# A change to a kernel

A Trainium2 kernel in Tile. Each change is traced through the code before it is run; then its result is given, and at the end why.

## The inputs

From the reference program:

~~~python
D_MODEL = 1024
BATCH = 1
SEQ = 1024
DEPTH = 2
CHUNK = 64
Q_BLOCK = 128
N_MIXERS = 2
HEAD_DIM = 128
N_MEM = 256
MEM_HEADS = 4
MEM_WIDTH = MEM_HEADS * HEAD_DIM
MIX_WIDTH = 2 * D_MODEL
CONV_WIDTH = MIX_WIDTH - MEM_WIDTH
CONV_KERNEL = 31
ATT_HEADS = (MIX_WIDTH - MEM_WIDTH) // HEAD_DIM
ATT_WIDTH = ATT_HEADS * HEAD_DIM
IDX_HEADS = 8
IDX_DIM = 64
TOPK_MAX = 256
ALPHA = (2 * DEPTH) ** 0.25
BETA = (8 * DEPTH) ** -0.25
LN_EPS = 1e-5
NEG = -1e30
A_SIZES = (2 * CONV_WIDTH, MEM_WIDTH, MIX_WIDTH)
B_SIZES = (ATT_WIDTH, HEAD_DIM, HEAD_DIM, IDX_HEADS * IDX_DIM, IDX_DIM, IDX_HEADS, MEM_WIDTH, MIX_WIDTH)
A_IN = sum(A_SIZES)
B_IN = sum(B_SIZES)
kernel_name = "hybrid_conformer_conv_dsa_memory_deepnorm"
_drawn_inputs = setup_inputs
def setup_inputs(seed: int = 0) -> dict:
    key = jax.random.key(seed)
    ks = jax.random.split(key, 24)
    n_a = (DEPTH + 1) // 2
    n_b = DEPTH // 2
    nrm = lambda k, shape, s: jax.random.normal(k, shape, jnp.float32) * s
    return {
        "x": nrm(ks[0], (BATCH, SEQ, D_MODEL), 1.0),
        "mem": nrm(ks[1], (BATCH, N_MEM, D_MODEL), 1.0),
        "mem_ln_g": 1.0 + nrm(ks[2], (D_MODEL,), 0.05),
        "mem_ln_b": nrm(ks[3], (D_MODEL,), 0.01),
        "a_w_in": nrm(ks[4], (n_a, D_MODEL, A_IN), D_MODEL ** -0.5),
        "a_conv_w": nrm(ks[5], (n_a, CONV_KERNEL, CONV_WIDTH), CONV_KERNEL ** -0.5),
        "a_conv_b": nrm(ks[6], (n_a, CONV_WIDTH), 0.01),
        "a_ln_g": 1.0 + nrm(ks[7], (n_a, CONV_WIDTH), 0.05),
        "a_ln_b": nrm(ks[8], (n_a, CONV_WIDTH), 0.01),
        "a_w_mkv": nrm(ks[9], (n_a, D_MODEL, 2 * MEM_WIDTH), D_MODEL ** -0.5),
        "a_w_out": nrm(ks[10], (n_a, MIX_WIDTH, D_MODEL), BETA * MIX_WIDTH ** -0.5),
        "a_post_g": 1.0 + nrm(ks[11], (n_a, D_MODEL), 0.05),
        "a_post_b": nrm(ks[12], (n_a, D_MODEL), 0.01),
        "b_w_in": nrm(ks[13], (n_b, D_MODEL, B_IN), D_MODEL ** -0.5),
        "b_w_mkv": nrm(ks[14], (n_b, D_MODEL, 2 * MEM_WIDTH), D_MODEL ** -0.5),
        "b_w_out": nrm(ks[15], (n_b, MIX_WIDTH, D_MODEL), BETA * MIX_WIDTH ** -0.5),
        "b_post_g": 1.0 + nrm(ks[16], (n_b, D_MODEL), 0.05),
        "b_post_b": nrm(ks[17], (n_b, D_MODEL), 0.01),
    }
def setup_inputs(seed=0):
    import zlib
    import numpy as np
    out = dict(_drawn_inputs(seed))
    spreads = {}
    factors = {'mem': 3.37,
     'mem_ln_g': 8.0,
     'mem_ln_b': 8.0,
     'a_conv_b': 8.0,
     'a_ln_g': 5.429,
     'a_ln_b': 23.798,
     'a_w_mkv': 3.966,
     'a_post_b': 4.281,
     'b_w_mkv': 5.126,
     'b_post_b': 5.761}
    for name, (base, spread) in spreads.items():
        noise = np.random.default_rng([zlib.crc32(name.encode()), seed]).standard_normal(out[name].shape)
        drawn = base * np.exp(spread * noise) if base else spread * noise
        out[name] = __import__('jax').numpy.asarray(drawn.astype(out[name].dtype))
    for name, factor in factors.items():
        out[name] = (out[name] * factor).astype(out[name].dtype)
    return out
~~~

## The kernel

This version passes the check below.

~~~python
import math
from contextlib import ExitStack
import concourse.bass as bass
import concourse.tile as tile
from concourse import mybir
from concourse.masks import make_identity
from concourse._compat import with_exitstack
F32 = mybir.dt.float32
F32R = mybir.dt.float32r
I32 = mybir.dt.int32
BF16 = mybir.dt.bfloat16
AF = mybir.ActivationFunctionType
OP = mybir.AluOpType
AX = mybir.AxisListType
PSUM = bass.MemoryType.PSUM
P = 128
T = 1024
D = 1024
KD = D // P
NMEM = 256
CONV_CH = 1536
NCONV = CONV_CH // P
TAPS = 31
MEM_HEADS = 4
ATT_HEADS = 12
IDX_HEADS = 8
IDX_DIM = 64
TOPK = 256
NB = T // P
ALPHA = 4 ** 0.25
LN_EPS = 1e-5
SCALE = P ** -0.5
BIG = 3.0e33
NEG = -1e30
A_QM = 3072
A_GATE = 3584
B_K = 1536
B_V = 1664
B_QI = 1792
B_KI = 2304
B_QM = 2376
B_GATE = 2888
SLOPES = [2.0 ** -(i + 1) for i in range(8)] + [2.0 ** -((2 * i + 1) / 2) for i in range(4)]
@with_exitstack
def trunk(ctx, tc, x, mem, mem_g, mem_b, a_w_in, conv_w, conv_b, ln_g, ln_b,
          a_w_mkv, a_w_out, a_pg, a_pb, b_w_in, b_w_mkv, b_w_out, b_pg, b_pb, out, dbg=None):
    nc = tc.nc
    dbg = dbg or {}
    def pool(name, side="left", **kw):
        return tc.tile_pool(name=name, bufs=1, side=side, reuse_waits="tile", **kw)
    const = ctx.enter_context(tc.tile_pool(name="const", bufs=1))
    xt = ctx.enter_context(tc.tile_pool(name="xt", bufs=1))
    wp = ctx.enter_context(tc.tile_pool(name="wp", bufs=1))
    small = ctx.enter_context(tc.tile_pool(name="small", bufs=4))
    ps = ctx.enter_context(tc.tile_pool(name="ps", bufs=1, space=PSUM))
    def low(n):
        return tc.high_priority(offset=-n)
    ident = const.tile([P, P], F32, name="ident")
    make_identity(nc, ident)
    ones = const.tile([P, P], F32, name="ones")
    nc.gpsimd.memset(ones, 1.0)
    eps = const.tile([P, 1], F32, name="eps")
    nc.gpsimd.memset(eps, LN_EPS)
    NR = TAPS + 5
    chan = const.tile([P, NCONV, NR], F32, name="chan")
    xhi = xt.tile([P, KD, T], F32R, name="xhi")
    xlo = xt.tile([P, KD, T], F32R, name="xlo")
    cnt = [0]
    def uid():
        cnt[0] += 1
        return cnt[0]
    def psum():
        return ps.tile([P, 512], F32, tag="pj", bufs=2, name=f"pj{uid()}")
    def psum_t():
        return ps.tile([P, 512], F32, tag="pt", bufs=2, name=f"pt{uid()}")
    def split_w(src3, shape):
        n = uid()
        raw = wp.tile(shape, F32, tag="wraw", bufs=4, name=f"wr{n}")
        nc.sync.dma_start(raw, src3)
        hi = wp.tile(shape, F32R, tag="whi", bufs=6, name=f"wh{n}")
        lo = wp.tile(shape, F32R, tag="wlo", bufs=6, name=f"wl{n}")
        nc.scalar.activation(hi, raw, AF.Copy)
        nc.gpsimd.tensor_tensor(lo, raw, hi.bitcast(F32), op=OP.subtract)
        return hi, lo
    def load_cols(w, c0, n=P):
        res = []
        for g in range(2):
            res.append(split_w(w[g * 512:(g + 1) * 512, c0:c0 + n].rearrange("(k p) c -> p k c", p=P), [P, 4, n]))
        return res
    def project(pieces, mhi, mlo, c0, n, o):
        for k in range(KD):
            hi, lo = pieces[k // 4]
            wh, wl = hi[:, k % 4, :], lo[:, k % 4, :]
            xh, xl = mhi[:, k, c0:c0 + n], mlo[:, k, c0:c0 + n]
            nc.tensor.matmul(o, wh, xh, start=(k == 0), stop=False)
            nc.tensor.matmul(o, wh, xl, start=False, stop=False)
            nc.tensor.matmul(o, wl, xh, start=False, stop=(k == KD - 1))
    def split_ps(hi, lo, src):
        nc.scalar.activation(hi, src, AF.Copy)
        nc.vector.tensor_tensor(lo, src, hi.bitcast(F32), op=OP.subtract)
    def split_sb(hi, lo, src):
        nc.scalar.activation(hi, src, AF.Copy)
        nc.gpsimd.tensor_tensor(lo, src, hi.bitcast(F32), op=OP.subtract)
    def ln_stats(src):
        n = uid()
        st = small.tile([P, 2, 6], F32, tag="bnst", name=f"bnst{n}")
        for i in range(2):
            nc.vector.bn_stats(st[:, i, :], src[:, i * 512:(i + 1) * 512])
        mv = small.tile([P, 2], F32, tag="bnmv", name=f"bnmv{n}")
        nc.vector.bn_aggr(mv, st)
        rs = small.tile([P, 1], F32, tag="bnrs", name=f"bnrs{n}")
        nc.scalar.activation(rs, mv[:, 1:2], AF.Sqrt, bias=eps)
        nc.vector.reciprocal(rs, rs)
        nb = small.tile([P, 1], F32, tag="bnnb", name=f"bnnb{n}")
        nc.vector.tensor_scalar(nb, mv[:, 0:1], rs, -1.0, op0=OP.mult, op1=OP.mult)
        return rs, nb
    def layer_norm(dst, src, g, b):
        rs, nb = ln_stats(src)
        nc.scalar.activation(dst, src, AF.Identity, bias=nb, scale=rs)
        nc.gpsimd.tensor_tensor(dst, dst, g, op=OP.mult)
        nc.vector.tensor_tensor(dst, dst, b, op=OP.add)
    def transpose_in(src, hi, lo, t, f=None):
        for g in range(2):
            o = psum_t()
            for j in range(4):
                k = 4 * g + j
                nc.tensor.transpose(o[:, j * P:(j + 1) * P], src[:, k * P:(k + 1) * P], ident)
            dh, dl = hi[:, 4 * g:4 * g + 4, t * P:(t + 1) * P], lo[:, 4 * g:4 * g + 4, t * P:(t + 1) * P]
            split_ps(dh, dl, o.rearrange("p (a b) -> p a b", a=4))
    def dram(name):
        return tc.dram_tile([P, T], F32, name=name)
    SC = {}
    with ExitStack() as actx:
        convp = actx.enter_context(pool("convp"))
        c_sh = convp.tile([P, T], F32, name="c_sh")
        sumd = convp.tile([P, T], F32, name="sumd")
        sumsq = convp.tile([P, T], F32, name="sumsq")
        def co_tile(name):
            return convp.tile([P, T], F32, tag="co", bufs=4, name=name)
        hctx = ExitStack()
        hp = hctx.enter_context(pool("hp"))
        psb = hctx.enter_context(pool("psb", space=PSUM))
        mctx = ExitStack()
        am = mctx.enter_context(pool("am", side="right"))
        for t in range(NB):
            xn = hp.tile([P, T], F32, tag="h", bufs=4, name=f"xn{t}")
            nc.sync.dma_start(xn, x[t * P:(t + 1) * P, :])
            transpose_in(xn, xhi, xlo, t)
        rows = [am.tile([NR, n], F32, tag="sg", bufs=2, name=f"rows{i}") for i, n in enumerate((T, 512))]
        with tc.high_priority(offset=300):
            nc.gpsimd.memset(rows[1][32:, :], 0.0)
            for i, sl in enumerate((slice(0, T), slice(T, CONV_CH))):
                nc.scalar.dma_start(rows[i][:TAPS, :], conv_w[:, sl])
                for j, v in enumerate((conv_b, ln_g, ln_b)):
                    nc.scalar.dma_start(rows[i][TAPS + j:TAPS + j + 1, :], v[sl].unsqueeze(0))
            for j, v in enumerate((mem_g, mem_b)):
                nc.scalar.dma_start(rows[0][TAPS + 3 + j:TAPS + 4 + j, :], v.unsqueeze(0))
        co = psum()
        cv = co[:, :NCONV * NR].rearrange("p (a b) -> p a b", a=NCONV)
        for i in range(NCONV):
            nc.tensor.transpose(cv[:, i, :], rows[i // 8][:, (i % 8) * P:(i % 8 + 1) * P], ident[:NR, :NR])
        nc.vector.tensor_copy(chan, cv)
        mhi = am.tile([P, KD, NMEM], F32R, name="mhi")
        mlo = am.tile([P, KD, NMEM], F32R, name="mlo")
        def mem_prep():
            mn = []
            for t in range(2):
                mt = am.tile([P, T], F32, tag="sg", bufs=2, name=f"mt{t}")
                nc.sync.dma_start(mt, mem[t * P:(t + 1) * P, :])
                rs, nb = ln_stats(mt)
                nc.scalar.activation(mt, mt, AF.Identity, bias=nb, scale=rs)
                mn.append(mt)
            for g in range(4):
                o = psum()
                ov = o.rearrange("p (a b) -> p a b", a=2)
                mf = am.tile([P, 2, NMEM], F32, tag="mp", bufs=1, name=f"mf{g}")
                for j in range(2):
                    k = 2 * g + j
                    for t in range(2):
                        nc.tensor.transpose(ov[:, j, t * P:(t + 1) * P], mn[t][:, k * P:(k + 1) * P], ident)
                    nc.vector.tensor_scalar(mf[:, j, :], ov[:, j, :], chan[:, k, TAPS + 3:TAPS + 4],
                                            chan[:, k, TAPS + 4:TAPS + 5], op0=OP.mult, op1=OP.add)
                split_sb(mhi[:, 2 * g:2 * g + 2, :], mlo[:, 2 * g:2 * g + 2, :], mf)
        def mem_kv(w, h, kv=None, raw=None):
            pc = load_cols(w, h * P)
            o = psum()
            project(pc, mhi, mlo, 0, NMEM, o[:, :NMEM])
            if raw is None:
                split_ps(kv[:, 0:256], kv[:, 512:768], o[:, :NMEM])
            else:
                nc.scalar.activation(raw[:, 0:256], o[:, :NMEM], AF.Copy)
            pc = load_cols(w, 512 + h * P)
            o = psum()
            project(pc, mhi, mlo, 0, NMEM, o[:, :NMEM])
            vt = am.tile([P, NMEM], F32, tag="vt", bufs=1, name=f"vt{uid()}")
            nc.scalar.activation(vt, o[:, :NMEM], AF.Copy)
            o = psum()
            for j in range(2):
                nc.tensor.transpose(o[:, j * P:(j + 1) * P], vt[:, j * P:(j + 1) * P], ident)
            if raw is None:
                split_ps(kv[:, 256:512], kv[:, 768:1024], o[:, :NMEM])
            else:
                nc.scalar.activation(raw[:, 256:512], o[:, :NMEM], AF.Copy)
        def silu_gate(pl, w, c0, dst):
            pc = load_cols(w, c0)
            for hf in range(2):
                o = psum()
                project(pc, xhi, xlo, hf * 512, 512, o)
                nc.scalar.activation(dst[:, hf * 512:(hf + 1) * 512], o, AF.Silu)
        def mem_attn(pl, w_in, qcol, gcol, h, kv, y):
            n = uid()
            sg = pl.tile([P, T], F32, tag="sg", bufs=2, name=f"msg{n}")
            silu_gate(pl, w_in, gcol + CONV_CH + h * P, sg)
            pc = load_cols(w_in, qcol + h * P)
            qh = pl.tile([P, T], F32R, tag="mqh", bufs=1, name=f"mqh{n}")
            ql = pl.tile([P, T], F32R, tag="mql", bufs=1, name=f"mql{n}")
            for hf in range(2):
                o = psum()
                project(pc, xhi, xlo, hf * 512, 512, o)
                split_ps(qh[:, hf * 512:(hf + 1) * 512], ql[:, hf * 512:(hf + 1) * 512], o)
            kh, vh, kl, vl = (kv[:, i * 256:(i + 1) * 256] for i in range(4))
            for hf in range(2):
                pn = pl.tile([P, 4, NMEM], F32, tag="mp", bufs=1, name=f"mp{n}_{hf}")
                mx = small.tile([P, 4], F32, tag="mx", name=f"mx{n}_{hf}")
                sm = small.tile([P, 4], F32, tag="sm", name=f"sm{n}_{hf}")
                for jj in range(2):
                    o = psum_t()
                    ov = o.rearrange("p (a b) -> p a b", a=2)
                    for j in range(2):
                        b = hf * 4 + jj * 2 + j
                        qs = slice(b * P, (b + 1) * P)
                        nc.tensor.matmul(ov[:, j, :], qh[:, qs], kh, start=True, stop=False)
                        nc.tensor.matmul(ov[:, j, :], qh[:, qs], kl, start=False, stop=False)
                        nc.tensor.matmul(ov[:, j, :], ql[:, qs], kh, start=False, stop=True)
                    ms = mx[:, jj * 2:jj * 2 + 2]
                    nc.vector.tensor_reduce(ms, ov, axis=AX.X, op=OP.max)
                    nc.vector.tensor_scalar(ms, ms, -SCALE, None, op0=OP.mult)
                    for j in range(2):
                        i = jj * 2 + j
                        nc.scalar.activation(pn[:, i, :], ov[:, j, :], AF.Exp, bias=mx[:, i:i + 1], scale=SCALE,
                                             accum_out=sm[:, i:i + 1])
                nc.vector.reciprocal(sm, sm)
                for i in range(4):
                    nc.gpsimd.tensor_scalar(pn[:, i, :], pn[:, i, :], sm[:, i:i + 1], 1.0, op0=OP.mult, op1=OP.mult)
                ph = pl.tile([P, 2, 512], F32R, tag="mph", bufs=1, name=f"mph{n}_{hf}")
                plo = pl.tile([P, 2, 512], F32R, tag="mpl", bufs=1, name=f"mpl{n}_{hf}")
                for k in range(2):
                    o = psum_t()
                    for i in range(4):
                        nc.tensor.transpose(o[:, i * P:(i + 1) * P], pn[:, i, k * P:(k + 1) * P], ident)
                    split_ps(ph[:, k, :], plo[:, k, :], o)
                o = psum_t()
                for k in range(2):
                    vs = slice(k * P, (k + 1) * P)
                    nc.tensor.matmul(o, vh[:, vs], ph[:, k, :], start=(k == 0), stop=False)
                    nc.tensor.matmul(o, vh[:, vs], plo[:, k, :], start=False, stop=False)
                    nc.tensor.matmul(o, vl[:, vs], ph[:, k, :], start=False, stop=(k == 1))
                hs = slice(hf * 512, (hf + 1) * 512)
                nc.vector.tensor_tensor(y[:, hs], o, sg[:, hs], op=OP.mult)
        def u_pair(i):
            h = hp.tile([P, T], F32, tag="h", bufs=4, name=f"h{i}")
            pg = load_cols(a_w_in, CONV_CH + i * P)
            pa = load_cols(a_w_in, i * P)
            for hf in range(2):
                og = psum()
                project(pg, xhi, xlo, hf * 512, 512, og)
                sig = hp.tile([P, 512], F32, tag="sig", bufs=2, name=f"sig{i}_{hf}")
                nc.scalar.activation(sig, og, AF.Sigmoid)
                oa = psum()
                project(pa, xhi, xlo, hf * 512, 512, oa)
                nc.vector.tensor_tensor(h[:, hf * 512:(hf + 1) * 512], oa, sig, op=OP.mult)
            return h
        conv_out = [None] * NCONV
        d_dram = [None] * NCONV
        def conv_pair(hs, i0):
            accs = []
            for i, h in zip((i0, i0 + 1), hs):
                acc = psb.tile([P, T], F32, tag="acc", bufs=2, name=f"acc{i}")
                nc.scalar.activation(acc, h, AF.Identity, bias=chan[:, i, TAPS:TAPS + 1], scale=chan[:, i, TAPS - 1:TAPS])
                accs.append(acc)
            for s in range(TAPS - 1, 0, -1):
                for i, h, acc in zip((i0, i0 + 1), hs, accs):
                    w = chan[:, i, TAPS - 1 - s:TAPS - s]
                    if s > 1:
                        dst = acc
                    else:
                        conv_out[i] = dst = co_tile(f"co{i}")
                        nc.scalar.activation(dst[:, 0:1], acc[:, 0:1], AF.Copy)
                    nc.vector.scalar_tensor_tensor(dst[:, s:], h[:, :T - s], w, acc[:, s:], op0=OP.mult, op1=OP.add)
            for i in (i0, i0 + 1):
                conv_stat(i)
        def conv_stat(i):
            d = conv_out[i]
            if i == 0:
                for hf in range(2):
                    o = psum()
                    nc.tensor.matmul(o, ones, d[:, hf * 512:(hf + 1) * 512], start=True, stop=True)
                    nc.scalar.activation(c_sh[:, hf * 512:(hf + 1) * 512], o, AF.Copy, scale=1.0 / P)
            nc.gpsimd.tensor_tensor(d, d, c_sh, op=OP.subtract)
            if i == 0:
                nc.scalar.activation(sumd, d, AF.Copy)
                nc.scalar.activation(sumsq, d, AF.Square)
            else:
                sq = hp.tile([P, T], F32, tag="sq", bufs=1, name=f"sq{i}")
                nc.scalar.activation(sq, d, AF.Square)
                nc.gpsimd.tensor_tensor(sumd, sumd, d, op=OP.add)
                nc.gpsimd.tensor_tensor(sumsq, sumsq, sq, op=OP.add)
            if i < NCONV - 4:
                d_dram[i] = dram(f"d_dram{i}")
                nc.sync.dma_start(d_dram[i], d)
        ymem_dram = [dram(f"yma{h}") for h in range(MEM_HEADS)]
        gate_dram = [dram(f"ga{i}") for i in range(NCONV)]
        kvb_dram = [dram(f"kvb{h}") for h in range(MEM_HEADS)]
        def head_a(h):
            kv = am.tile([P, T], F32R, tag="kv", bufs=1, name=f"kva{h}")
            mem_kv(a_w_mkv, h, kv=kv)
            y = am.tile([P, T], F32, tag="y", bufs=1, name=f"ya{h}")
            mem_attn(am, a_w_in, A_QM, A_GATE, h, kv, y)
            nc.sync.dma_start(ymem_dram[h], y)
        def kv_b(h):
            kr = am.tile([P, 512], F32, tag="mp", bufs=1, name=f"kvr{h}")
            mem_kv(b_w_mkv, h, raw=kr)
            nc.sync.dma_start(kvb_dram[h][:, :512], kr)
        def gate_a(i):
            sg = am.tile([P, T], F32, tag="sg", bufs=2, name=f"ga{i}")
            silu_gate(am, a_w_in, A_GATE + i * P, sg)
            nc.sync.dma_start(gate_dram[i], sg)
        def u_conv(i):
            hs = [u_pair(i), u_pair(i + 1)]
            with low(50000):
                conv_pair(hs, i)
        u_conv(0)
        u_conv(2)
        mem_prep()
        gate_a(0)
        u_conv(4)
        head_a(0)
        u_conv(6)
        head_a(1)
        u_conv(8)
        head_a(2)
        u_conv(10)
        head_a(3)
        for i in range(1, NCONV):
            gate_a(i)
        for h in range(MEM_HEADS):
            kv_b(h)
        mctx.close()
        if "A1" in dbg:
            for i in range(NCONV):
                if d_dram[i] is not None:
                    continue
                nc.sync.dma_start(out[i * 64:i * 64 + 64, :], conv_out[i][:64])
            return
        octx = ExitStack()
        ao = octx.enter_context(pool("ao", side="right"))
        acc = [ao.tile([P, T], F32, name=f"accA{t}") for t in range(NB)]
        def out_group(w_out, k0, yh, yl, acc, t_order, first=None, after=None):
            wts, cur = None, None
            for (hf, t) in t_order:
                if hf != cur:
                    cur = hf
                    wts = [split_w(w_out[(k0 + k) * P:(k0 + k + 1) * P, hf * 512:(hf + 1) * 512], [P, 512])
                           for k in range(4)]
                o = psum()
                tsl = slice(t * P, (t + 1) * P)
                for k in range(4):
                    wh, wl = wts[k]
                    nc.tensor.matmul(o, yh[:, k, tsl], wh, start=(k == 0), stop=False)
                    nc.tensor.matmul(o, yh[:, k, tsl], wl, start=False, stop=False)
                    nc.tensor.matmul(o, yl[:, k, tsl], wh, start=False, stop=(k == 3))
                a = acc[t][:, hf * 512:(hf + 1) * 512]
                if first is not None:
                    xr = first(t, hf)
                    nc.vector.scalar_tensor_tensor(a, xr, ALPHA, o, op0=OP.mult, op1=OP.add)
                else:
                    nc.vector.tensor_tensor(a, o, a, op=OP.add)
                if after is not None:
                    after(t, hf)
        half_major = [(hf, t) for hf in range(2) for t in range(NB)]
        last_order = [(hf, q * 4 + t) for q in range(2) for hf in range(2) for t in range(4)]
        def load_y(pl, src, dh, dl):
            raw = pl.tile([P, T], F32, tag="gt", bufs=2, name=f"yraw{uid()}")
            nc.sync.dma_start(raw, src)
            split_sb(dh, dl, raw)
        for h in range(MEM_HEADS):
            load_y(ao, ymem_dram[h], xhi[:, h, :], xlo[:, h, :])
        def xres(t, hf):
            xr = ao.tile([P, 512], F32, tag="xr", bufs=2, name=f"xr{t}_{hf}")
            nc.sync.dma_start(xr, x[t * P:(t + 1) * P, hf * 512:(hf + 1) * 512])
            return xr
        stp = psum_t()
        for t in range(NB):
            nc.tensor.matmul(stp[:, t:t + 1], sumd[:, t * P:(t + 1) * P], ones[:, 0:1], start=True, stop=True)
            nc.tensor.matmul(stp[:, 8 + t:9 + t], sumsq[:, t * P:(t + 1) * P], ones[:, 0:1], start=True, stop=True)
        stv = small.tile([P, 16], F32, name="stv")
        nc.vector.tensor_scalar(stv, stp[:, :16], 1.0 / CONV_CH, None, op0=OP.mult)
        m2 = small.tile([P, 8], F32, name="m2")
        nc.vector.tensor_tensor(m2, stv[:, 0:8], stv[:, 0:8], op=OP.mult)
        nc.vector.tensor_tensor(stv[:, 8:16], stv[:, 8:16], m2, op=OP.subtract)
        nc.scalar.activation(stv[:, 8:16], stv[:, 8:16], AF.Sqrt, bias=eps)
        nc.vector.reciprocal(stv[:, 8:16], stv[:, 8:16])
        bc = [sumd, sumsq]
        for q in range(2):
            for g in range(2):
                dgt = ao.tile([P, 4, P], F32, tag="xr", bufs=2, name=f"dg{q}_{g}")
                o = psum_t()
                for j in range(4):
                    t = q * 8 + g * 4 + j
                    nc.vector.tensor_scalar(dgt[:, j, :], ident, stv[:, t:t + 1], None, op0=OP.mult)
                nc.tensor.matmul(o, ones, dgt.rearrange("p a b -> p (a b)"), start=True, stop=True)
                nc.scalar.activation(bc[q][:, g * 512:(g + 1) * 512], o, AF.Copy)
        mean_b, rstd_b = bc
        out_group(a_w_out, 12, xhi[:, 0:4, :], xlo[:, 0:4, :], acc, half_major, first=xres)
        def conv_y(i, dh, dl):
            if d_dram[i] is not None:
                d = co_tile(f"dr{i}")
                nc.sync.dma_start(d, d_dram[i])
            else:
                d = conv_out[i]
            gt = ao.tile([P, T], F32, tag="gt", bufs=2, name=f"gt{i}")
            nc.sync.dma_start(gt, gate_dram[i])
            nc.vector.tensor_tensor(d, d, mean_b, op=OP.subtract)
            nc.vector.tensor_tensor(d, d, rstd_b, op=OP.mult)
            nc.scalar.activation(d, d, AF.Silu, bias=chan[:, i, TAPS + 2:TAPS + 3], scale=chan[:, i, TAPS + 1:TAPS + 2])
            nc.vector.tensor_tensor(d, d, gt, op=OP.mult)
            split_sb(dh, dl, d)
        hctx.close()
        yy = octx.enter_context(pool("yy"))
        yhi = yy.tile([P, 4, T], F32R, name="yhi")
        ylo = yy.tile([P, 4, T], F32R, name="ylo")
        groups = [([8, 9, 10, 11], xhi[:, 4:8, :], xlo[:, 4:8, :]), ([0, 1, 2, 3], xhi[:, 0:4, :], xlo[:, 0:4, :]),
                  ([4, 5, 6, 7], yhi, ylo)]
        for ids, yh, yl in groups[:2]:
            for j, i in enumerate(ids):
                conv_y(i, yh[:, j, :], yl[:, j, :])
            out_group(a_w_out, ids[0], yh, yl, acc, half_major)
        ids, yh, yl = groups[2]
        for j, i in enumerate(ids):
            conv_y(i, yh[:, j, :], yl[:, j, :])
        pgt, pbt = co_tile("pgt"), co_tile("pbt")
        nc.sync.dma_start(pgt, a_pg.partition_broadcast(P))
        nc.sync.dma_start(pbt, a_pb.partition_broadcast(P))
        x1_dram = [dram(f"x1_{t}") for t in range(NB)]
        done = [0] * NB
        def finish_a(t, hf):
            done[t] += 1
            if done[t] < 2:
                return
            z = co_tile(f"x1n{t}")
            layer_norm(z, acc[t], pgt, pbt)
            nc.sync.dma_start(x1_dram[t], z)
            transpose_in(z, xhi, xlo, t)
            if "A2" in dbg:
                nc.sync.dma_start(out[t * P:(t + 1) * P, :], z)
        out_group(a_w_out, ids[0], yh, yl, acc, last_order, after=finish_a)
        octx.close()
    if "A2" in dbg:
        return
    with ExitStack() as bctx:
        bs = bctx.enter_context(pool("bs"))
        slots = [bs.tile([P, T], F32, name=f"xs{i}") for i in range(5)]
        where = {2: (0, 0), 4: (0, 384), 3: (1, 0), 0: (1, 512), 1: (1, 640), 5: (2, 0), 6: (3, 0), 7: (4, 0)}
        def nk(b):
            return (b + 1) * P
        def parts(b):
            n = nk(b)
            return [(0, n)] if n <= 512 else [(0, n // 2), (n // 2, n // 2)]
        def xs(b):
            i, c = where[b]
            return slots[i][:, c:c + nk(b)]
        def in_parts(ap, b):
            return ap.rearrange("p (a c) -> p a c", a=len(parts(b)))
        kh = bs.tile([P, T], F32R, name="kh")
        kl = bs.tile([P, T], F32R, name="kl")
        vh = bs.tile([P, NB, P], F32R, name="vh")
        vl = bs.tile([P, NB, P], F32R, name="vl")
        tau = bs.tile([P, 6], F32, name="tau")
        gate_d = [dram(f"gb{i}") for i in range(ATT_HEADS)]
        yb_d = [dram(f"yb{i}") for i in range(ATT_HEADS + MEM_HEADS)]
        psS_ctx = ExitStack()
        psS = psS_ctx.enter_context(pool("psS", space=PSUM))
        def psum_s():
            return psS.tile([P, 2, 512], F32, tag="S", bufs=2, name=f"S{uid()}")
        with ExitStack() as ictx:
            bi = ictx.enter_context(pool("bi"))
            NQ = T - 2 * P
            kf = bi.tile([P, T], F32, name="kf")
            wt = bi.tile([P, T], F32, name="wt")
            khh = bi.tile([P, T], F32R, name="khh")
            kll = bi.tile([P, T], F32R, name="kll")
            win = bi.tile([P, 6, IDX_HEADS], F32, name="win")
            pc = load_cols(b_w_in, B_KI, IDX_DIM + IDX_HEADS)
            for hf in range(2):
                hs = slice(hf * 512, (hf + 1) * 512)
                o = psum()
                project(pc, xhi, xlo, hf * 512, 512, o[:IDX_DIM + IDX_HEADS, :])
                nc.scalar.activation(kf[:IDX_DIM, hs], o[:IDX_DIM, :], AF.Copy)
                nc.scalar.activation(wt[64:72, hs], o[64:72, :], AF.Copy)
                nc.sync.dma_start(kf[64:128, hs], kf[0:64, hs])
                nc.scalar.activation(khh[:, hs], kf[:, hs], AF.Copy)
                nc.vector.tensor_tensor(kll[:, hs], kf[:, hs], khh[:, hs].bitcast(F32), op=OP.subtract)
            qs = []
            for i in range(4):
                pc = load_cols(b_w_in, B_QI + i * P)
                qf = bi.tile([P, NQ], F32, tag="qf", bufs=2, name=f"qf{i}")
                for c, n in ((0, 512), (512, 256)):
                    o = psum()
                    project(pc, xhi, xlo, 2 * P + c, n, o[:, :n])
                    nc.scalar.activation(qf[:, c:c + n], o[:, :n], AF.Copy)
                qw = bi.tile([P, NQ], F32, tag="qw", bufs=1, name=f"qw{i}")
                nc.sync.dma_start(qw[0:64, :], qf[64:128, :])
                nc.sync.dma_start(qw[64:128, :], qf[0:64, :])
                hw = bi.tile([P, NQ], F32R, tag="hw", bufs=1, name=f"hw{i}")
                nc.scalar.activation(hw, qw, AF.Copy)
                for e in range(2):
                    t = bi.tile([P, NQ], F32R, name=f"qs{2 * i + e}")
                    a, z = slice(64 * e, 64 * e + 64), slice(64 - 64 * e, 128 - 64 * e)
                    nc.scalar.activation(t[a, :], qf[a, :], AF.Copy)
                    nc.vector.tensor_tensor(t[z, :], qw[z, :], hw[z, :].bitcast(F32), op=OP.subtract)
                    qs.append((t, a))
            o = psum()
            ov = o[:, :6 * IDX_HEADS].rearrange("p (a b) -> p a b", a=6)
            for b in range(2, NB):
                nc.tensor.transpose(ov[:, b - 2, :], wt[64:72, b * P:(b + 1) * P], ident[64:72, 64:72])
            nc.vector.tensor_copy(win, ov)
            for b in range(2, NB):
                n = nk(b)
                blk = slice((b - 2) * P, (b - 1) * P)
                pt = parts(b)
                for h in range(IDX_HEADS):
                    t, a = qs[h]
                    S = psum_s()
                    for i, (c, m) in enumerate(pt):
                        nc.tensor.matmul(S[:, i, :m], t[:, blk], khh[:, c:c + m], start=True, stop=False)
                        nc.tensor.matmul(S[:, i, :m], t[a, blk], kll[a, c:c + m], start=False, stop=True)
                    r = bi.tile([P, T], F32, tag="relu", bufs=2, name=f"relu{b}_{h}")
                    nc.scalar.activation(in_parts(r[:, :n], b), S[:, :len(pt), :pt[0][1]], AF.Relu)
                    w = win[:, b - 2, h:h + 1]
                    if h == 0:
                        nc.vector.tensor_scalar(xs(b), r[:, :n], w, None, op0=OP.mult)
                    else:
                        nc.vector.scalar_tensor_tensor(xs(b), r[:, :n], w, xs(b), op0=OP.mult, op1=OP.add)
                nc.gpsimd.memset(xs(b)[0:64, n - 64:n], NEG)
            pc = load_cols(b_w_in, B_K)
            for hf in range(2):
                hs = slice(hf * 512, (hf + 1) * 512)
                o = psum()
                project(pc, xhi, xlo, hf * 512, 512, o)
                split_ps(kh[:, hs], kl[:, hs], o)
            pc = load_cols(b_w_in, B_V)
            vt = bi.tile([P, T], F32, name="vt")
            for hf in range(2):
                o = psum()
                project(pc, xhi, xlo, hf * 512, 512, o)
                nc.scalar.activation(vt[:, hf * 512:(hf + 1) * 512], o, AF.Copy)
            for hf in range(2):
                o = psum()
                for j in range(4):
                    k = hf * 4 + j
                    nc.tensor.transpose(o[:, j * P:(j + 1) * P], vt[:, k * P:(k + 1) * P], ident)
                split_ps(vh[:, hf * 4:hf * 4 + 4, :], vl[:, hf * 4:hf * 4 + 4, :], o.rearrange("p (a b) -> p a b", a=4))
        if "B1" in dbg:
            for b in range(2, NB):
                nc.sync.dma_start(out[b * P:(b + 1) * P, :nk(b)], xs(b))
            return
        with ExitStack() as kctx:
            bm = kctx.enter_context(pool("bm"))
            def threshold():
                def stile(name, dt=F32, bufs=1):
                    return bm.tile([P, 6], dt, tag="s" + name, bufs=bufs, name=name + str(uid()))
                def count(th, c):
                    for b in range(2, NB):
                        j = bm.tile([P, T], BF16, tag="junk", bufs=1, name=f"junk{uid()}")
                        nc.vector.tensor_scalar(j[:, :nk(b)], xs(b), th[:, b - 2:b - 1], None, op0=OP.is_ge, op1=OP.add,
                                                accum_out=c[:, b - 2:b - 1])
                m = stile("m", I32)
                nc.vector.memset(m, 0)
                sgn = stile("sgn")
                c = stile("c")
                nc.vector.memset(sgn, 0.0)
                count(sgn, c)
                nc.vector.tensor_scalar(sgn, c, TOPK - 0.5, 2.0, op0=OP.is_ge, op1=OP.mult)
                nc.vector.tensor_scalar(sgn, sgn, -1.0, None, op0=OP.add)
                for bit in range(30, -1, -1):
                    cand = stile("cand", I32)
                    nc.vector.tensor_scalar(cand, m, 1 << bit, None, op0=OP.bitwise_or)
                    cf = stile("cf")
                    nc.vector.tensor_tensor(cf, cand.bitcast(F32), sgn, op=OP.mult)
                    c = stile("c")
                    count(cf, c)
                    nc.vector.scalar_tensor_tensor(c, c, -(TOPK - 0.5), sgn, op0=OP.add, op1=OP.mult)
                    kp = stile("kp", I32)
                    nc.vector.tensor_scalar(kp, c, 0.0, None, op0=OP.is_gt)
                    nc.vector.copy_predicated(m, kp, cand)
                mf = m.bitcast(F32)
                up = stile("up")
                nc.vector.scalar_tensor_tensor(up, mf, 0.6 * 2.0 ** -23, mf, op0=OP.mult, op1=OP.add)
                nc.vector.tensor_scalar(up, up, 2.0 ** -126, -1.0, op0=OP.max, op1=OP.mult)
                pos = stile("pos", I32)
                nc.vector.tensor_scalar(pos, sgn, 0.0, None, op0=OP.is_gt)
                nc.vector.tensor_copy(tau, up)
                nc.vector.copy_predicated(tau, pos, mf)
            def select():
                it = bm.tile([P, T], I32, tag="dist", bufs=1, name="iota")
                nc.gpsimd.iota(it, pattern=[[1, T]], base=0, channel_multiplier=-1)
                D0 = bm.tile([P, T], F32, name="D0")
                nc.vector.tensor_copy(D0, it)
                off = bm.tile([P, NB], F32, name="off")
                for b in range(NB):
                    nc.gpsimd.memset(off[:, b:b + 1], -float(P * b))
                for b in range(2):
                    nc.scalar.activation(xs(b), D0[:, :nk(b)], AF.Abs, bias=off[:, b:b + 1])
                for b in range(2, NB):
                    n = nk(b)
                    x = xs(b)
                    th = tau[:, b - 2:b - 1]
                    cg = bm.tile([P, 1], F32, tag="cg", bufs=2, name=f"cg{b}")
                    eq = bm.tile([P, T], F32, tag="eq", bufs=1, name=f"eq{b}")[:, :n]
                    cs = bm.tile([P, T], F32, tag="cs", bufs=1, name=f"cs{b}")[:, :n]
                    dist = bm.tile([P, T], F32, tag="dist", bufs=1, name=f"dist{b}")[:, :n]
                    nc.vector.tensor_scalar(cs, x, th, None, op0=OP.is_gt, op1=OP.add, accum_out=cg)
                    nc.vector.tensor_scalar(cg, cg, -1.0, float(TOPK), op0=OP.mult, op1=OP.add)
                    nc.vector.tensor_scalar(eq, x, th, None, op0=OP.is_equal)
                    nc.vector.tensor_tensor_scan(cs, eq, eq, 0.0, op0=OP.add, op1=OP.max)
                    nc.vector.scalar_tensor_tensor(eq, cs, cg, eq, op0=OP.is_gt, op1=OP.mult)
                    nc.vector.scalar_tensor_tensor(eq, x, th, eq, op0=OP.is_lt, op1=OP.max)
                    nc.scalar.activation(dist, D0[:, :n], AF.Abs, bias=off[:, b:b + 1])
                    nc.vector.scalar_tensor_tensor(x, eq, BIG, dist, op0=OP.mult, op1=OP.add)
                for b in range(NB):
                    nc.gpsimd.memset(xs(b)[0:64, nk(b) - 64:nk(b)], BIG)
            with low(2500):
                threshold()
                select()
            for h in range(MEM_HEADS):
                kr = bm.tile([P, 512], F32, tag="kvr", bufs=1, name=f"kvrb{h}")
                nc.sync.dma_start(kr, kvb_dram[h][:, :512])
                kv = bm.tile([P, T], F32R, tag="kv", bufs=1, name=f"kvB{h}")
                split_sb(kv[:, :512], kv[:, 512:], kr)
                y = bm.tile([P, T], F32, tag="y", bufs=2, name=f"ymb{h}")
                mem_attn(bm, b_w_in, B_QM, B_GATE, h, kv, y)
                nc.sync.dma_start(yb_d[ATT_HEADS + h], y)
            for i in range(ATT_HEADS):
                sg = bm.tile([P, T], F32, tag="sg", bufs=2, name=f"gB{i}")
                silu_gate(bm, b_w_in, B_GATE + i * P, sg)
                nc.sync.dma_start(gate_d[i], sg)
        if "B2" in dbg:
            for b in range(NB):
                nc.sync.dma_start(out[b * P:(b + 1) * P, :nk(b)], xs(b))
            return
        with ExitStack() as tctx:
            ba = tctx.enter_context(pool("ba"))
            for h in range(ATT_HEADS):
                pc = load_cols(b_w_in, h * P)
                qh = ba.tile([P, T], F32R, tag="qh", bufs=2, name=f"qh{h}")
                ql = ba.tile([P, T], F32R, tag="ql", bufs=2, name=f"ql{h}")
                for hf in range(2):
                    o = psum()
                    project(pc, xhi, xlo, hf * 512, 512, o)
                    split_ps(qh[:, hf * 512:(hf + 1) * 512], ql[:, hf * 512:(hf + 1) * 512], o)
                sg = ba.tile([P, T], F32, tag="sg", bufs=1, name=f"sgB{h}")
                nc.sync.dma_start(sg, gate_d[h])
                y = ba.tile([P, T], F32, tag="y", bufs=1, name=f"yB{h}")
                pv = None
                for j in range(4):
                    ptiles = []
                    mx = small.tile([P, 2], F32, tag="mx", name=f"mxB{h}_{j}")
                    sm = small.tile([P, 2], F32, tag="sm", name=f"smB{h}_{j}")
                    for e in range(2):
                        b = 2 * j + e
                        n = nk(b)
                        blk = slice(b * P, (b + 1) * P)
                        pt = parts(b)
                        S = psum_s()
                        for i, (c, m) in enumerate(pt):
                            m = max(m, 256)
                            nc.tensor.matmul(S[:, i, :m], qh[:, blk], kh[:, c:c + m], start=True, stop=False)
                            nc.tensor.matmul(S[:, i, :m], qh[:, blk], kl[:, c:c + m], start=False, stop=False)
                            nc.tensor.matmul(S[:, i, :m], ql[:, blk], kh[:, c:c + m], start=False, stop=True)
                        t = ba.tile([P, T], F32, tag="t", bufs=3, name=f"t{h}_{b}")[:, :n]
                        nc.vector.scalar_tensor_tensor(in_parts(t, b), in_parts(xs(b), b), -SLOPES[h] / SCALE,
                                                       S[:, :len(pt), :pt[0][1]], op0=OP.mult, op1=OP.add)
                        nc.vector.tensor_reduce(mx[:, e:e + 1], t, axis=AX.X, op=OP.max)
                        nc.vector.tensor_scalar(mx[:, e:e + 1], mx[:, e:e + 1], -SCALE, None, op0=OP.mult)
                        nc.scalar.activation(t, t, AF.Exp, bias=mx[:, e:e + 1], scale=SCALE, accum_out=sm[:, e:e + 1])
                        nc.vector.reciprocal(sm[:, e:e + 1], sm[:, e:e + 1])
                        nc.gpsimd.tensor_scalar(t, t, sm[:, e:e + 1], 1.0, op0=OP.mult, op1=OP.mult)
                        ptiles.append(t)
                    ph = ba.tile([P, NB, 256], F32R, tag="ph", bufs=2, name=f"ph{h}_{j}")
                    pl = ba.tile([P, NB, 256], F32R, tag="pl", bufs=2, name=f"pl{h}_{j}")
                    for kp in range(j + 1):
                        o = psum()
                        ov = o.rearrange("p (a b) -> p a b", a=2)
                        for kk in range(2):
                            k = 2 * kp + kk
                            for e in range(2):
                                if k <= 2 * j + e:
                                    nc.tensor.transpose(ov[:, kk, e * P:(e + 1) * P], ptiles[e][:, k * P:(k + 1) * P], ident)
                        if kp < j:
                            split_ps(ph[:, 2 * kp:2 * kp + 2, :], pl[:, 2 * kp:2 * kp + 2, :], ov)
                        else:
                            split_ps(ph[:, 2 * j, :], pl[:, 2 * j, :], ov[:, 0, :])
                            split_ps(ph[:, 2 * j + 1, P:], pl[:, 2 * j + 1, P:], ov[:, 1, P:])
                            nc.gpsimd.memset(ph[:, 2 * j + 1, :P].bitcast(F32), 0.0)
                            nc.gpsimd.memset(pl[:, 2 * j + 1, :P].bitcast(F32), 0.0)
                    if j % 2 == 0:
                        pv = psum()
                    po = pv[:, (j % 2) * 256:(j % 2) * 256 + 256]
                    last = 2 * j + 1
                    for k in range(last + 1):
                        nc.tensor.matmul(po, vh[:, k, :], ph[:, k, :], start=(k == 0), stop=False)
                        nc.tensor.matmul(po, vh[:, k, :], pl[:, k, :], start=False, stop=False)
                        nc.tensor.matmul(po, vl[:, k, :], ph[:, k, :], start=False, stop=(k == last))
                    if j % 2 == 1:
                        hs = slice((j // 2) * 512, (j // 2 + 1) * 512)
                        nc.vector.tensor_tensor(y[:, hs], pv, sg[:, hs], op=OP.mult)
                nc.sync.dma_start(yb_d[h], y)
        psS_ctx.close()
    with ExitStack() as octx:
        bo = octx.enter_context(pool("bo"))
        acc = [bo.tile([P, T], F32, name=f"accB{t}") for t in range(NB)]
        gt, bt = bo.tile([P, T], F32, name="gtB"), bo.tile([P, T], F32, name="btB")
        nc.sync.dma_start(gt, b_pg.partition_broadcast(P))
        nc.sync.dma_start(bt, b_pb.partition_broadcast(P))
        def x1res(t, hf):
            xr = bo.tile([P, 512], F32, tag="xr", bufs=3, name=f"xrB{t}_{hf}")
            nc.sync.dma_start(xr, x1_dram[t][:, hf * 512:(hf + 1) * 512])
            return xr
        doneb = [0] * NB
        def finish_b(t, hf):
            doneb[t] += 1
            if doneb[t] < 2:
                return
            z = bo.tile([P, T], F32, tag="z", bufs=2, name=f"zB{t}")
            layer_norm(z, acc[t], gt, bt)
            nc.sync.dma_start(out[t * P:(t + 1) * P, :], z)
        for gi, k0 in enumerate((12, 0, 4, 8)):
            sl = slice(4 * (gi % 2), 4 * (gi % 2) + 4)
            yh, yl = xhi[:, sl, :], xlo[:, sl, :]
            for j in range(4):
                load_y(bo, yb_d[k0 + j], yh[:, j, :], yl[:, j, :])
            out_group(b_w_out, k0, yh, yl, acc, last_order if gi == 3 else half_major,
                      first=x1res if gi == 0 else None, after=finish_b if gi == 3 else None)
_INS = ["x", "mem", "mem_ln_g", "mem_ln_b", "a_w_in", "a_conv_w", "a_conv_b", "a_ln_g", "a_ln_b", "a_w_mkv", "a_w_out",
        "a_post_g", "a_post_b", "b_w_in", "b_w_mkv", "b_w_out", "b_post_g", "b_post_b"]
_SQUEEZE = {n for n in _INS if n not in ("mem_ln_g", "mem_ln_b")}
def kernel(**inputs):
    import numpy as _np
    import concourse.bacc as _bacc
    import concourse.tile as _tile
    from concourse import mybir as _mybir
    from concourse.bass_utils import run_bass_kernel_spmd as _run
    nc = _bacc.Bacc("TRN2", target_bir_lowering=False, num_devices=1)
    arrays, args = {}, []
    for name in _INS:
        a = _np.ascontiguousarray(inputs[name])
        arrays[f"in_{name}_dram"] = a
        ap = nc.dram_tensor(f"in_{name}_dram", a.shape, _mybir.dt.from_np(a.dtype), kind="ExternalInput").ap()
        args.append(ap[0] if name in _SQUEEZE else ap)
    shape = inputs["x"].shape
    o = nc.dram_tensor("out_0_dram", shape, F32, kind="ExternalOutput").ap()
    with _tile.TileContext(nc) as tc:
        trunk(tc, *args, o[0])
    r = _run(nc, [arrays], core_ids=[0])
    return r.results[0]["out_0_dram"]
~~~

## The check

Each version is built for the chip and then run in the instruction-level simulator with its race detector on. The run must end, and the outputs must be finite and agree with the reference within bounds. A version can fail by a data race, a semaphore race, a deadlock, NaN or inf, wrong values, a read of memory that it has not written, or a refusal by the build. The simulator fills memory that was never written with NaN and refuses most reads of bytes that still belong to an earlier tile. Tile gives a tile its slot at its first write; tiles of one tag take their slots in the order in which the code first writes them, while other ready work may be reordered; a deadlock over slots is found when the kernel is built.

## Change 1, to the kernel above

~~~diff
--- before.py
+++ after.py
@@ -53,6 +53,7 @@
     wp = ctx.enter_context(tc.tile_pool(name="wp", bufs=1))
     small = ctx.enter_context(tc.tile_pool(name="small", bufs=4))
     ps = ctx.enter_context(tc.tile_pool(name="ps", bufs=1, space=PSUM))
+    KVB_AT = (4, 6, 8, 11)
     def low(n):
         return tc.high_priority(offset=-n)
     ident = const.tile([P, P], F32, name="ident")
@@ -75,7 +76,7 @@
         return ps.tile([P, 512], F32, tag="pt", bufs=2, name=f"pt{uid()}")
     def split_w(src3, shape):
         n = uid()
-        raw = wp.tile(shape, F32, tag="wraw", bufs=4, name=f"wr{n}")
+        raw = wp.tile(shape, F32, tag="wraw", bufs=3, name=f"wr{n}")
         nc.sync.dma_start(raw, src3)
         hi = wp.tile(shape, F32R, tag="whi", bufs=6, name=f"wh{n}")
         lo = wp.tile(shape, F32R, tag="wlo", bufs=6, name=f"wl{n}")
@@ -132,13 +133,13 @@
     SC = {}
     with ExitStack() as actx:
         convp = actx.enter_context(pool("convp"))
-        c_sh = convp.tile([P, T], F32, name="c_sh")
         sumd = convp.tile([P, T], F32, name="sumd")
         sumsq = convp.tile([P, T], F32, name="sumsq")
         def co_tile(name):
             return convp.tile([P, T], F32, tag="co", bufs=4, name=name)
         hctx = ExitStack()
         hp = hctx.enter_context(pool("hp"))
+        c_sh = hp.tile([P, T], F32, name="c_sh")
         psb = hctx.enter_context(pool("psb", space=PSUM))
         mctx = ExitStack()
         am = mctx.enter_context(pool("am", side="right"))
@@ -192,7 +193,7 @@
             pc = load_cols(w, 512 + h * P)
             o = psum()
             project(pc, mhi, mlo, 0, NMEM, o[:, :NMEM])
-            vt = am.tile([P, NMEM], F32, tag="vt", bufs=1, name=f"vt{uid()}")
+            vt = am.tile([P, NMEM], F32, tag="mp", bufs=1, name=f"vt{uid()}")
             nc.scalar.activation(vt, o[:, :NMEM], AF.Copy)
             o = psum()
             for j in range(2):
@@ -292,10 +293,11 @@
         def conv_stat(i):
             d = conv_out[i]
             if i == 0:
+                o = psb.tile([P, T], F32, tag="acc", bufs=2, name="cmean")
                 for hf in range(2):
-                    o = psum()
-                    nc.tensor.matmul(o, ones, d[:, hf * 512:(hf + 1) * 512], start=True, stop=True)
-                    nc.scalar.activation(c_sh[:, hf * 512:(hf + 1) * 512], o, AF.Copy, scale=1.0 / P)
+                    hs = slice(hf * 512, (hf + 1) * 512)
+                    nc.tensor.matmul(o[:, hs], ones, d[:, hs], start=True, stop=True)
+                    nc.scalar.activation(c_sh[:, hs], o[:, hs], AF.Copy, scale=1.0 / P)
             nc.gpsimd.tensor_tensor(d, d, c_sh, op=OP.subtract)
             if i == 0:
                 nc.scalar.activation(sumd, d, AF.Copy)
@@ -343,8 +345,12 @@
         head_a(3)
         for i in range(1, NCONV):
             gate_a(i)
-        for h in range(MEM_HEADS):
-            kv_b(h)
+            if i in KVB_AT:
+                kv_b(KVB_AT.index(i))
+        hctx.close()
+        yy = actx.enter_context(pool("yy"))
+        yhi = yy.tile([P, 4, T], F32R, name="yhi")
+        ylo = yy.tile([P, 4, T], F32R, name="ylo")
         mctx.close()
         if "A1" in dbg:
             for i in range(NCONV):
@@ -384,7 +390,7 @@
             nc.sync.dma_start(raw, src)
             split_sb(dh, dl, raw)
         for h in range(MEM_HEADS):
-            load_y(ao, ymem_dram[h], xhi[:, h, :], xlo[:, h, :])
+            load_y(ao, ymem_dram[h], yhi[:, h, :], ylo[:, h, :])
         def xres(t, hf):
             xr = ao.tile([P, 512], F32, tag="xr", bufs=2, name=f"xr{t}_{hf}")
             nc.sync.dma_start(xr, x[t * P:(t + 1) * P, hf * 512:(hf + 1) * 512])
@@ -411,7 +417,7 @@
                 nc.tensor.matmul(o, ones, dgt.rearrange("p a b -> p (a b)"), start=True, stop=True)
                 nc.scalar.activation(bc[q][:, g * 512:(g + 1) * 512], o, AF.Copy)
         mean_b, rstd_b = bc
-        out_group(a_w_out, 12, xhi[:, 0:4, :], xlo[:, 0:4, :], acc, half_major, first=xres)
+        out_group(a_w_out, 12, yhi, ylo, acc, half_major, first=xres)
         def conv_y(i, dh, dl):
             if d_dram[i] is not None:
                 d = co_tile(f"dr{i}")
@@ -425,10 +431,6 @@
             nc.scalar.activation(d, d, AF.Silu, bias=chan[:, i, TAPS + 2:TAPS + 3], scale=chan[:, i, TAPS + 1:TAPS + 2])
             nc.vector.tensor_tensor(d, d, gt, op=OP.mult)
             split_sb(dh, dl, d)
-        hctx.close()
-        yy = octx.enter_context(pool("yy"))
-        yhi = yy.tile([P, 4, T], F32R, name="yhi")
-        ylo = yy.tile([P, 4, T], F32R, name="ylo")
         groups = [([8, 9, 10, 11], xhi[:, 4:8, :], xlo[:, 4:8, :]), ([0, 1, 2, 3], xhi[:, 0:4, :], xlo[:, 0:4, :]),
                   ([4, 5, 6, 7], yhi, ylo)]
         for ids, yh, yl in groups[:2]:
~~~

### Trace

1. The diff, hunk by hunk.
 - `KVB_AT = (4, 6, 8, 11)` is a new tuple.
 - `wraw` in `wp` goes from 4 slots to 3.
 - `c_sh` moves from `convp` to `hp`.
 - `vt` in `mem_kv` moves from tag `vt` to tag `mp` of `am`, `bufs=1`.
 - The mean in `conv_stat(0)` moves from two `psum()` tiles to one `acc` tile of `psb`, two banks wide.
 - The `kv_b` calls move inside the `gate_a` loop. `hctx.close()` and the `yy` pool move ahead of `mctx.close()`, and `yy` now belongs to `actx`.
 - `load_y` of the memory heads and the first `out_group` use `yhi`/`ylo` in place of `xhi`/`xlo` chunks 0 to 3.
 - The old close and allocation of `yy` after `conv_y` are removed.

2. `KVB_AT`: the loop `for i in range(1, NCONV)` covers 1 to 11. At i=4, 6, 8, 11 `KVB_AT.index(i)` gives 0, 1, 2, 3. Each `kvb_dram[h]` is written exactly once, and all four are read later in phase B. Indices close.

3. `wraw` with three slots: can a fourth `split_w` block for ever? `raw` is written by the DMA, read by `nc.scalar.activation(hi, raw, AF.Copy)` and by the GpSimd subtract, and by nothing later. Its release needs only the `whi`/`wlo` slots of its own call. `out_group` keeps four `hi`/`lo` pairs live out of six and no `raw` past its own split. The three-slot ring moves on.

4. `c_sh` in `hp`: written in `conv_stat(0)` and read by every `nc.gpsimd.tensor_tensor(d, d, c_sh, op=OP.subtract)` up to i=11. All those calls are traced before `hctx.close()`. The low priority delays them, but releases depend on all accessors, so `yy` bytes over `hp` wait for them. No read of `c_sh` stands after the close. Closed.

5. `cmean` in tag `acc`, two slots. Bytes: [128, 1024] fp32 is 4 KiB, two banks, and each half `o[:, hs]` is 512 columns, one whole bank per matmul, with `start=True, stop=True`. `acc0` and `acc1` hold both slots when `conv_stat(0)` comes. Could `cmean` wait on itself? The last reads of `acc0` are the s=1 `scalar_tensor_tensor` and the copy of column 0, both in front of the matmul in data order and neither needing `cmean`. `acc0` is released and `cmean` enters. `acc2` follows in code order and waits for either `acc1` or `cmean`. PSUM banks: `pj` 2, `pt` 2, `acc` 4, total 8. Closed.

6. `vt` in tag `mp`. Other users of `mp` in `am`: `mf` (2 KiB), `pn` (4 KiB), `kr` (2 KiB), all `bufs=1`. First caller of `mem_kv` is `head_a(0)`, with `raw=None`. There `vt` is written after the last `mf` was read by `split_sb`; `pn` of `mem_attn` is written after `vt` has been transposed. In this path no two `mp` tiles must be live together. The same holds for heads 1 to 3.

7. The other caller, `kv_b(0)`, reached at i=4:
 - `kr = am.tile([P, 512], F32, tag="mp", bufs=1, ...)`, still on `mp`; the diff leaves it alone.
 - `mem_kv(b_w_mkv, h, raw=kr)` first runs `nc.scalar.activation(raw[:, 0:256], o[:, :NMEM], AF.Copy)`. This is the first write of `kr`, so `kr` takes the only slot of `mp`.
 - After the second projection comes `nc.scalar.activation(vt, o[:, :NMEM], AF.Copy)`, the first write of `vt`. It needs an `mp` slot, and the single one is held by `kr`.
 - `kr` is released after its last accessors: `nc.scalar.activation(raw[:, 256:512], o[:, :NMEM], AF.Copy)` and `nc.sync.dma_start(kvb_dram[h][:, :512], kr)`.
 - That write of `raw[:, 256:512]` reads the `o` filled by `nc.tensor.transpose(..., vt[:, j * P:(j + 1) * P], ident)`, which needs `vt` written.
 The chain is vt write, kr release, second kr write, transpose, vt write: a cycle.

8. Is there an order that escapes it? Tiles of one tag are first written in code order, and `kr`'s write of columns 0 to 255 stands ahead of `vt`'s. A late `kr` does not help, since `vt` may not go ahead of it. The slot is sized for the largest tile of the tag, 4 KiB, but it remains one slot; 2 KiB plus 1 KiB cannot share it. In the version before, `vt` had its own tag, which is why the two could coexist. The suspicion stands on every schedule.

9. Could space refuse the build first? `yy` is opened while `am` is still open, so both count. Per-partition bytes, with small tiles rounded up to 32:
 - `const`: 512 + 512 + 32 + 1728 = 2784.
 - `xt`: 65536.
 - `wp`: 3·2048 + 12·2048 = 30720.
 - `small`: bnst 256, five tags of 128 = 640, stv 256, m2 128; 1280.
 - `convp`: 8192 + 16384 = 24576.
 - `yy`: 32768.
 - `am`: sg 8192, mhi 8192, mlo 8192, and mp, kv, y, mqh, mql, mph, mpl at 4096 each, 28672; 53248.
 The sum is 210912. The Trainium skill (SBUF) gives about 208 KiB usable, 212992. It fits by about 2,000 bytes. While `hp` (28672 with `c_sh`) is open the total is 206816, less. After `mctx.close()`, `ao` needs 32768 + 8192 + 4096 = 45056, less than `am`.

10. Pool order: `hctx` holds `hp` and `psb`, both left; `am` is on the right. Closing `hp` ahead of `am` leaves each side last-in first-out. `yy` is on top of `convp` and leaves before it at the end of `actx`.

11. `yhi`/`ylo` for the memory heads: `load_y` writes chunks 0 to 3 before the first `out_group` reads them. Later `conv_y` for channels 4 to 7 overwrites the same tiles, a write-after-read on tracked tiles. `xhi[:, 4:8, :]` and `xhi[:, 0:4, :]` are still written by `conv_y` before their groups read them. The values are unchanged.

12. Weighing: the only fault found is the single `mp` slot asked for by `vt` while `kr` holds it until `vt` has been used. It does not depend on timing, and the space sum gives no earlier refusal. The slot allocator should find no way forward at `kv_b(0)` and report a deadlock when the kernel is built.

Verdict before the run: it deadlocks (chance of passing: 2 in 100).

### Result

The version deadlocked.

~~~text
DeadlockException: Deadlock detected!
Tile vt254_4115 (needed by I-4116, InstActivation from kernel.py::197) is waiting for a slot of tag 'mp' of pool 'am' (bufs=1); all of that tag's slots are held by kvr0_4039.
Tile wh267_4295 (needed by I-4297, InstActivation from kernel.py::83) is waiting for a slot of tag 'whi' of pool 'wp' (bufs=6); all of that tag's slots are held by wh256_4125, wh257_4131, wh260_4191, wh261_4197, wh264_4257, wh265_4263.
Tile wr273_4344 (needed by I-4345, InstDMACopy from kernel.py::80) is waiting for a slot of tag 'wraw' of pool 'wp' (bufs=3); all of that tag's slots are held by wr267_4293, wr268_4299, wr272_4338.
Tile dr0_5532 (needed by I-5533, InstDMACopy from kernel.py::424) is waiting for a slot of tag 'co' of pool 'convp' (bufs=4); all of that tag's slots are held by co10_3432, co11_3435, co8_2765, co9_2768.
If the tiles on a line above must be live at the same time, raise bufs= for their tag or give some of them another tag.
  line 764, in kernel: with _tile.TileContext(nc) as tc:
~~~

## Trying a fix

Step 7 found this fault: the message's vt254 waits at line 197 for the one slot of tag mp (bufs=1), held by kvr0. The whi, wraw and co lines follow from it or wait behind it. kr needs a slot outside mp while vt lives; tag y is idle after head_a(3).

~~~diff
--- before.py
+++ after.py
@@ -321,5 +321,5 @@
             nc.sync.dma_start(ymem_dram[h], y)
         def kv_b(h):
-            kr = am.tile([P, 512], F32, tag="mp", bufs=1, name=f"kvr{h}")
+            kr = am.tile([P, 512], F32, tag="y", bufs=1, name=f"kvr{h}")
             mem_kv(b_w_mkv, h, raw=kr)
             nc.sync.dma_start(kvb_dram[h][:, :512], kr)
~~~

The 2 KiB kr fits the 4 KiB slot of y, which the store of ya3 frees before any kv_b call, so vt can enter mp and the cycle is gone for all four heads. Each later kr waits only for the previous store. The total stays at 210912 bytes. What remains is a second fault hidden behind the deadlock, chiefly in the early yy pool or cmean; neither shows one in the code, so a pass is likely. Chance of passing: 93 in 100.

The patched version passed the check.

The patched version passed, so the run confirms that no other fault was hidden behind the deadlock for this check; it was not run on a chip. The patch cures the fault and keeps each hunk of the change. It gives up little: the first `kr` now shares its slot with the last head's `y`, and waits for that store. No run tested a single hunk alone.

## Why change 1 failed

The rule is that two tiles of one tag need two slots when an access of the first to be written depends on a write of the second. It follows from the stated slot-at-first-write order and from a release that waits for a tile's last access. Before the change `vt` had its own tag, so `kr` could keep the slot of `mp` through both of its writes and its store.

On a chip. The build stops while the instructions are being ordered, so no program exists and nothing reaches a chip.

The trace in hindsight. Step 7 decided it, naming `kr` as holder and `vt` as waiter, and step 8 ruled out an escape by order; both hold. The sum in step 9 recounts to 210912 bytes, about 2,000 under the usable space of about 208 KiB, and the patched version adds none. Its pass agrees with what the trace had reasoned about `wraw` with three slots, `cmean` on tag `acc`, `c_sh` in `hp`, the early `yy` and the memory heads in `yhi`/`ylo`, though only for all of them together.

To carry over. When a tile moves onto a shared one-slot tag, follow every caller of its helper and check whether the caller's own tile on that tag is written before the new tile and still needed after it. Here `head_a` was harmless and only `kv_b` closed the cycle.
